# A change to a kernel

A Trainium2 kernel in Tile. Each change is traced through the code before it is run; then its result is given, and at the end why.

## The inputs

From the reference program:

~~~python
D_MODEL = 2048
BATCH = 1
SEQ = 256
DEPTH = 2
GRID_W = 64
CTX_LEN = 256
MIX = D_MODEL
N_MIXERS = 4
BR = MIX // N_MIXERS
S5_GSIZE = 16
S5_GROUPS = BR // S5_GSIZE
S5_STATE = 64
HY_ORDER = 2
HY_EMB = 33
HY_BANDS = (HY_EMB - 1) // 2
HY_FFN = 64
HY_SHORT = 3
HY_FAST_DECAY = 0.3
HY_SLOW_DECAY = 1.5
HY_TARGET = 1e-2
RET_HEADS = 4
RET_DK = BR // RET_HEADS
RET_DV = BR // RET_HEADS
RET_CHUNK = 128
GLA_HEADS = 4
GLA_KW = BR // 2
GLA_DK = GLA_KW // GLA_HEADS
GLA_DV = BR // GLA_HEADS
GLA_LR = 16
GLA_TAU = 16.0
GLA_CHUNK = 64
ROPE_BASE = 10000.0
EPS = 1e-6
SEGMENTS = (
    ('s5_u', BR), ('s5_g', BR),
    ('hy_x', 3 * BR), ('hy_g', BR),
    ('ret_q', RET_HEADS * RET_DK), ('ret_k', RET_HEADS * RET_DK), ('ret_v', BR), ('ret_g', BR),
    ('gla_q', GLA_KW), ('gla_k', GLA_KW), ('gla_v', BR), ('gla_lr', 2 * GLA_LR), ('gla_g', BR),
)
SEG_NAMES = tuple(name for name, _ in SEGMENTS)
IN_W = sum(size for _, size in SEGMENTS)
F32 = jnp.float32
~~~

The reference program's inputs, by name, type and shape:

~~~text
x: float32 [1, 256, 2048]
c: float32 [1, 2048]
ctx: float32 [1, 256, 2048]
c_ctx: float32 [2048]
norm_w: float32 [2, 2048]
ada_w: float32 [2, 2048, 6144]
ada_b: float32 [2, 6144]
w_in: float32 [2, 2048, 6688]
w_out: float32 [2, 2048, 2048]
s5_a_re: float32 [2, 2, 32, 64]
s5_a_im: float32 [2, 2, 32, 64]
s5_log_dt: float32 [2, 2, 32]
s5_b_re: float32 [2, 2, 32, 64, 16]
s5_b_im: float32 [2, 2, 32, 64, 16]
s5_c_re: float32 [2, 2, 32, 16, 64]
s5_c_im: float32 [2, 2, 32, 16, 64]
s5_d: float32 [2, 512]
s5_glu_w: float32 [2, 512, 512]
s5_glu_b: float32 [2, 512]
hy_conv_w: float32 [2, 3, 1536]
hy_conv_b: float32 [2, 1536]
hy_w1: float32 [2, 33, 64]
hy_b1: float32 [2, 64]
hy_f1: float32 [2, 64]
hy_w2: float32 [2, 64, 64]
hy_b2: float32 [2, 64]
hy_f2: float32 [2, 64]
hy_w3: float32 [2, 64, 64]
hy_b3: float32 [2, 64]
hy_f3: float32 [2, 64]
hy_w4: float32 [2, 64, 2048]
hy_bias: float32 [2, 2, 512]
ret_norm_w: float32 [2, 512]
gla_gate_w: float32 [2, 2, 16, 256]
gla_gate_b: float32 [2, 2, 256]
gla_norm_w: float32 [2, 512]
final_norm_w: float32 [2048]
~~~

## The kernel

This version passes the check below. Parts that the changes do not touch are left out, as marked.

~~~python
import math
from contextlib import ExitStack
import numpy as np
import concourse.bass as bass
import concourse.tile as tile
from concourse import mybir
from concourse._compat import with_exitstack
F32 = mybir.dt.float32
F32R = mybir.dt.float32r
I32 = mybir.dt.int32
AF = mybir.ActivationFunctionType
OP = mybir.AluOpType
PSUM = bass.MemoryType.PSUM
DRAM = bass.MemoryType.DRAM
D = 2048
KT = D // 128
IN_W = 6688
LC = 256
T = 512
OFF = {'s5_u': 0, 's5_g': 512, 'hy_x': 1024, 'hy_g': 2560, 'ret_q': 3072, 'ret_k': 3584, 'ret_v': 4096,
       'ret_g': 4608, 'gla_q': 5120, 'gla_k': 5376, 'gla_v': 5632, 'gla_lr': 6144, 'gla_g': 6176}
EPS = 1e-6
MAGIC = 12582912.0
# ... lines 24 to 28 left out
PI = float(np.nextafter(np.float32(math.pi), np.float32(0)))
# ... lines 30 to 38 left out
    cs, cd = np.cos(a) + np.sin(a), np.cos(a) - np.sin(a)
# ... lines 40 to 52 left out
    wp = 2.0 * math.pi * np.arange(256, dtype=f8)[:, None] / 256
# ... lines 54 to 71 left out
    ac = pos[:, None] * (10000.0 ** (-np.arange(64, dtype=f8) / 64))
    ang = np.concatenate([ac, al], 0).T
    c['rope'] = np.stack([np.concatenate([np.cos(ang)] * 2, 0), np.concatenate([-np.sin(ang), np.sin(ang)], 0)], 1)
    sm = np.ones((128, 512))
# ... lines 76 to 87 left out
STAGES = (0, 1, 2, 4, 6, 8)
GRP, GRP0 = 4, 4
ENG = {'p': 'pp', 'm': 'pv', 'v': 'vv'}
HOW = 'tvtvtvtv'
CS = 4
QS = 0
EV = 'ss'
POOLW = 4
ELENG0 = 'pv'
ELF = 9
EG = (3, 9)
MARK = lambda label: None
LAST = ['']
def mark(label):
    LAST[0] = label
    MARK(label)
class Net:
    def __init__(self, ctx, tc, I, C):
        self.tc, self.nc, self.I, self.C = tc, tc.nc, I, C
        nc = tc.nc
        self.kp = ctx.enter_context(tc.tile_pool(name="kp", bufs=1))
        self.sm = ctx.enter_context(tc.tile_pool(name="sm", bufs=2))
        self.tp = ctx.enter_context(tc.tile_pool(name="tp", bufs=2))
        self.ps = ctx.enter_context(tc.tile_pool(name="ps", bufs=4, space=PSUM))
        self.dr = ctx.enter_context(tc.tile_pool(name="dr", bufs=2, space=DRAM))
        self.wp = ctx.enter_context(tc.tile_pool(name="wp", bufs=4))
        self.acp = ctx.enter_context(tc.tile_pool(name="acp", bufs=4))
        self.hp = ctx.enter_context(tc.tile_pool(name="hp", bufs=32))
        kp = self.kp
        self.K = {}
        t = kp.tile([128, 400], F32, name="c_kc")
        nc.scalar.dma_start(t, C['kc'])
        self.K.update(ident=t[:, :128], ones=t[:, 128:256], qidx=t[:, 256:320], mdiag=t[:, 320:336],
                      ones1=t[:, 336:400].rearrange("p (v m) -> p v m", v=2))
        self.eps = kp.tile([128, 1], F32, name="eps")
        nc.vector.memset(self.eps, EPS)
        self.hpi = kp.tile([128, 1], F32, name="hpi")
# ... lines 125 to 128 left out
        self.cur = 'A'
    def t2(self):
        return self.tp.tile([128, 512], F32, name="m" + self.cur, tag="m" + self.cur, bufs=NM[self.cur])
    def trt(self):
        return self.tp.tile([128, 512], F32, name="tr", tag="tr", bufs=NTR)
    def hs(self, dt=F32R):
        return self.hp.tile([128, 512], dt, name="hs", tag="hs", bufs=32)
    def const2(self, ap):
        t = self.t2()
        n = 1
        for d in ap.shape[1:]:
            n *= d
        v = t[:ap.shape[0], :n]
        if len(ap.shape) > 2:
            ap = ap.rearrange("p a b -> p (a b)")
        self.nc.scalar.dma_start(v, ap)
        return v
    def pm(self):
        return self.ps.tile([128, 512], F32, name="p" + self.cur, tag="p" + self.cur, bufs=2)
    def pj(self):
        return self.ps.tile([128, 512], F32, name="pj", tag="pj", bufs=3)
    def cp(self, out, in_, eng='s'):
        if eng == 's':
            self.nc.scalar.copy(out, in_)
        elif eng == 'v':
            self.nc.vector.tensor_copy(out, in_)
        else:
            self.nc.gpsimd.tensor_copy(out, in_)
    def tt(self, out, a, b, op, eng='v'):
        (self.nc.vector if eng == 'v' else self.nc.gpsimd).tensor_tensor(out, a, b, op=op)
    def mul(self, out, a, b, eng='v'):
        self.tt(out, a, b, OP.mult, eng)
    def add(self, out, a, b, eng='v'):
        self.tt(out, a, b, OP.add, eng)
    def sub(self, out, a, b, eng='v'):
        self.tt(out, a, b, OP.subtract, eng)
    def stt(self, out, in0, scalar, in1, op0=OP.mult, op1=OP.add):
        self.nc.vector.scalar_tensor_tensor(out, in0, scalar, in1, op0=op0, op1=op1)
    def mm(self, out, lhsT, rhs, start=True, stop=True):
        self.nc.tensor.matmul(out, lhsT, rhs, start=start, stop=stop)
    def tr(self, out, in_):
        p = in_.shape[0]
        self.nc.tensor.transpose(out, in_, self.K['ident'][:p, :p])
    def reduce_2pi(self, r, x, n):
        nc = self.nc
        nc.vector.tensor_scalar(n, x, 1.0 / (2 * math.pi), MAGIC, op0=OP.mult, op1=OP.add)
        nc.vector.tensor_scalar(n, n, MAGIC, None, op0=OP.subtract)
        self.stt(r, n, -C1, x)
        self.stt(r, n, -C2, r)
        self.stt(r, n, -C3, r)
        nc.vector.tensor_scalar(r, r, PI, -PI, op0=OP.min, op1=OP.max)
    def exp_acc(self, out, x, n, r, ni):
# ... lines 181 to 194 left out
        self.stt(out, out, 1.0, ni.bitcast(F32), op0=OP.add, op1=OP.mult)
    def rsqrt_mean(self, r, ss, n, c0=0, g=1):
        r, ss = (x.rearrange("p (g c) -> p g c", g=g)[:, :, c0:] for x in (r, ss))
        self.nc.scalar.activation(r, ss, AF.Sqrt, bias=self.eps[:r.shape[0]], scale=1.0 / n)
        self.nc.vector.reciprocal(r, r)
    VEC = {'norm_w': (0, 16), 'glu_b': (16, 4), 'conv_w': (20, 36), 'conv_b': (56, 12), 'hy_bias': (68, 8),
           'ret_norm': (76, 4), 'gla_norm': (80, 4), 'gate_b': (84, 4)}
    def vectors(self, i):
        nc, I = self.nc, self.I
# ... lines 204 to 212 left out
        v = self.sm.tile([128, 88], F32, name="vec")
        self.cp(v, p[:, :88], 'v')
        return v
    def gla(self, i, v, qd, kd_, vd, lrs, lat_only, y_cb):
        mark(f'gla{i}')
        nc, K = self.nc, self.K
# ... lines 219 to 232 left out
        lo = 256 if lat_only else 0
        gbo = self.VEC['gate_b'][0]
        for ct in range(2):
# ... lines 236 to 243 left out
            QS, KS, QI, SLOT = {}, {}, {}, {}
            for d in range(2):
# ... lines 246 to 271 left out
                dec = self.sm.tile([128, 8], F32, name="dec")
# ... lines 273 to 283 left out
                S = [self.t2(), self.t2()]
# ... lines 285 to 303 left out
            ss = self.sm.tile([128, 8], F32, name="gss")
# ... lines 305 to 337 left out
    def norm_part(self, po, o, ss):
        j = self.sm.tile([128, 128], F32, name="junk")
        self.nc.scalar.activation(j, po, AF.Square, accum_out=ss)
        self.cp(o, po)
    def norm_out(self, o, r, lo, h, y_cb):
        p = self.pm()
        for n, x in enumerate(o):
            self.nc.vector.tensor_scalar(x, x, r[:, n:n + 1], None, op0=OP.mult)
            self.tr(p[:, lo + n * 128:lo + (n + 1) * 128], x)
        y_cb(h, p)
    def ret(self, qd, kd, vd, lat_only, y_cb):
# ... lines 349 to 355 left out
        for h in range(4):
# ... lines 357 to 381 left out
            ss = self.sm.tile([128, 4], F32, name="rss")
# ... lines 383 to 401 left out
    def hy_filters(self, i):
        nc, I, K = self.nc, self.I, self.K
        mark(f'hyf{i}')
        sv = self.sm.tile([128, 6], F32, name="hyv", bufs=1)
# ... lines 406 to 428 left out
        return h
    def hy_kf(self, i, kfd):
        nc, I, K = self.nc, self.I, self.K
        mark(f'hykf{i}')
# ... lines 433 to 483 left out
    def hy_conv(self, v, ct, p, lat_only):
        nc = self.nc
        wo, bo = self.VEC['conv_w'][0], self.VEC['conv_b'][0]
        w = [v[:, wo + j * 12 + ct:wo + j * 12 + ct + 1] for j in range(3)]
        x = self.trt()
        n = 256 if lat_only else 512
        nc.scalar.activation(x[:, :n], p[:, :n], AF.Identity, bias=v[:, bo + ct:bo + ct + 1], scale=w[1])
        xs, pv = (a[:, :n].rearrange("p (s t) -> p s t", t=256) for a in (x, p))
        self.stt(xs[:, :, 1:], pv[:, :, :-1], w[0], xs[:, :, 1:])
        self.stt(xs[:, :, :-1], pv[:, :, 1:], w[2], xs[:, :, :-1])
        return x
    def hyena(self, i, v, kfd, xd, lat_only, y_cb):
        mark(f'hyena{i}')
        nc = self.nc
        ns = 1 if lat_only else 2
# ... lines 499 to 506 left out
        for o in range(2):
            for s in range(ns):
# ... lines 509 to 522 left out
                Y = {}
# ... lines 524 to 565 left out
    def cmul(self, orr, oi, ar, ai, br, bi, t1, t2, eng=('v', 'v')):
        e0, e1 = eng
        self.mul(orr, ar, br, e0)
        self.mul(t1, ai, bi, e0)
        self.sub(orr, orr, t1, e0)
        self.mul(oi, ar, bi, e1)
        self.mul(t2, ai, br, e1)
        self.add(oi, oi, t2, e1)
    def s5_params(self, i):
        mark(f's5par{i}')
        nc, I, K = self.nc, self.I, self.K
        P = {}
# ... lines 578 to 581 left out
        ld = self.sm.tile([32, 2], F32, name="s5ld", bufs=1)
# ... lines 583 to 589 left out
        a_re, a_im, dt, lam, mag, th, r, n, sn, cs, den, t1, co_re, co_im, nr, t8 = (sa[:, k] for k in range(16))
        prm = self.sm.tile([128, 2, 32], F32, name="s5prm", bufs=1)
# ... lines 592 to 605 left out
        nc.scalar.activation(cs, t1, AF.Sin, scale=-1.0, bias=self.hpi)
# ... lines 607 to 630 left out
        py, px = (self.t2().rearrange("p (r g t) -> p r g t", r=2, t=8) for _ in range(2))
        lo, hi = slice(0, 64), slice(64, 128)
# ... lines 633 to 638 left out
        P.update(px=px, py=py, ph=ph, rho=rho)
# ... lines 640 to 644 left out
        cbr = self.sm.tile([128, 33, 16], F32, name="cbr", bufs=1)
        cbi = self.sm.tile([128, 33, 16], F32, name="cbi", bufs=1)
# ... lines 647 to 653 left out
        dq = self.sm.tile([128, 8], F32, name="s5d", bufs=1)
# ... lines 655 to 674 left out
    def s5_gen(self, i, P, hb):
        mark(f's5gen{i}')
        nc, K = self.nc, self.K
# ... lines 678 to 716 left out
        kd = self.dr.tile([128, 240], F32, name="kd")
        nc.sync.dma_start(kd, kc[:, :240])
        M = self.t2()
# ... lines 720 to 731 left out
        ang, cs = t1[:, :256], t1[:, 256:]
# ... lines 733 to 738 left out
        nc.scalar.activation(cs, ang, AF.Sin, scale=-1.0, bias=self.hpi)
# ... lines 740 to 771 left out
        lo, hi = slice(0, 64), slice(64, 128)
# ... lines 773 to 778 left out
        py = self.pm()
        q0 = 32 if lat_only else 0
        nq = 64 - q0
# ... lines 782 to 795 left out
    def s5_store_u(self, ud):
        def f(ct, p):
            x = self.trt()
            self.cp(x.rearrange("p (t q) -> p t q", t=8)[:, ::-1], p.rearrange("p (q t) -> p t q", t=8))
            self.nc.sync.dma_start(ud[ct * 8:(ct + 1) * 8].rearrange("g (i t) q -> (g i) (t q)", t=8), x)
        return f
    def s5_mix(self, i, P, v, ud, lat_only, y_cb):
        nc, I = self.nc, self.I
        nq = 32 if lat_only else 64
        yd = self.dr.tile([32, 128, nq], F32, name=f"yd{i}", bufs=1)
        for b in range(4):
            U = self.t2()
            nc.sync.dma_start(U.rearrange("p (g q) -> p g q", g=8), ud[b * 8:(b + 1) * 8].rearrange("g p q -> p g q"))
            y = self.t2()
            for h in range(2):
                G = P.pop('G0', None) or self.s5_gen(i, P, 2 * b + h)
                self.s5_run(U[:, h * 256:(h + 1) * 256], G, lat_only, y[:, h * 4 * nq:(h + 1) * 4 * nq])
            nc.sync.dma_start(yd[b * 8:(b + 1) * 8].rearrange("g p q -> p g q"), y[:, :8 * nq].rearrange("p (g q) -> p g q", g=8))
        mark(f's5glu{i}')
        g = []
        n = 8 * nq
        gb = self.VEC['glu_b'][0]
        for ct in range(4):
            y = self.t2()
            nc.sync.dma_start(y[:, :n], yd[ct * 8:(ct + 1) * 8].rearrange("g (o t) q -> (g o) (t q)", t=8))
            nc.scalar.activation(y[:, :n], y[:, :n], AF.Gelu_apprx_tanh)
            g.append(y)
        w = []
        for k in range(4):
            x = self.t2()
            nc.sync.dma_start(x, I['s5_glu_w'][i, k * 128:(k + 1) * 128])
            w.append(x)
        for ct in range(4):
            p = self.pm()
            for k in range(4):
                self.mm(p[:, :n], w[k][:, ct * 128:(ct + 1) * 128], g[k][:, :n], start=k == 0, stop=k == 3)
            s = self.t2()
            nc.scalar.activation(s[:, :n], p[:, :n], AF.Sigmoid, bias=v[:, gb + ct:gb + ct + 1])
            o = self.t2()
            tq = lambda x: x[:, :n].rearrange("p (t q) -> p t q", t=8)
            self.mul(o[:, :n].rearrange("p (q t) -> p t q", t=8), tq(g[ct]), tq(s))
            y_cb(ct, o)
    def s5_test(self, i, v, u_src, lat_only, wo):
        ud = self.dr.tile([32, 128, 64], F32, name="ud")
        for ct in range(4):
# ... lines 841 to 843 left out
            self.s5_store_u(ud)(ct, p)
        def cb(ct, o):
            p = self.pm()
            lo = 256 if lat_only else 0
            self.cp(p[:, lo:], o[:, :512 - lo])
            wo(ct, p)
        P = self.s5_params(i)
        self.s5_mix(i, P, v, ud, lat_only, cb)
    def split(self, hi, lo, x, eng='v'):
        self.nc.scalar.copy(hi, x)
        self.sub(lo, x, hi.bitcast(F32), eng)
    def raw(self):
        return self.wp.tile([128, 2, 272], F32, name="raw", tag="raw", bufs=NRAW)
    def whl(self, tag):
        return self.wp.tile([128, 2, 272], F32R, name=tag, tag=tag, bufs=NHL)
    def wpart(self, src, r0, c0, w, step=True, keep=False):
        raw = self.raw()[:, :, :w]
        self.nc.sync.dma_start(raw, src[r0:r0 + 256, c0:c0 + w].rearrange("(k p) c -> p k c", p=128))
        if keep:
            hi, lo = (self.tp.tile([128, 2, 256], F32R, name="m" + t, tag="m" + t, bufs=NM[t])[:, :, :w] for t in 'AB')
        else:
            hi, lo = self.whl('whi')[:, :, :w], self.whl('wlo')[:, :, :w]
        self.nw += 1
        self.split(hi, lo, raw, 'g' if step and self.nw % POOLW == 0 else 'v')
        if step:
            self.due += self.rate
            n = int(self.due)
            self.due -= n
            self.step(n)
        return hi, lo
    def step(self, n=1):
        lab = LAST[0]
        for _ in range(n):
            next(self.bg, None)
        mark(lab)
    def proj_part(self, W, kq, c0, ps, t0, first, last, step=True):
        hi, lo = self.wpart(W, kq * 256, c0, 256, step)
        for j in range(2):
            cs = slice(j * 128, (j + 1) * 128)
            o = ps[j][:, t0:]
            for k in range(2):
                xh, xl = self.hh[kq * 2 + k][:, t0:], self.hl[kq * 2 + k][:, t0:]
                self.mm(o, hi[:, k, cs], xh, start=first and k == 0, stop=False)
                self.mm(o, hi[:, k, cs], xl, start=False, stop=False)
                self.mm(o, lo[:, k, cs], xh, start=False, stop=last and k == 1)
    def proj_t(self, W, c0, ncol, t0, cb, step=True):
        mark(f'pt{int(t0 > 0)}@{c0}')
        for a in range(0, ncol, 256):
            ps = [self.pj(), self.pj()]
            for kq in range(8):
                self.proj_part(W, kq, c0 + a, ps, t0, kq == 0, kq == 7, step)
            for j in range(2):
                cb(a // 128 + j, ps[j])
    def proj_wide(self, W, c0, cb, steps):
        mark(f'pw@{c0}')
        self.cur, cur = 'B', self.cur
        ps = [self.pj(), self.pj(), self.pm(), self.pm()]
        self.cur = cur
        for kq in range(8):
            for a in range(2):
                self.proj_part(W, kq, c0 + a * 256, ps[2 * a:2 * a + 2], 0, kq == 0, kq == 7, False)
                self.step(steps)
        for j in range(4):
            cb(j, ps[j])
    def proj_n(self, W, c0, w, toks, cb, banks=None, order=range(8), step=True, keep=False):
        mark(f'pn{len(toks)}@{c0}')
        per = 1 if keep else 512 // w
        banks = [b() for b in banks or [self.pj] * (-(-len(toks) // per))]
        parts = {}
        def part(nq):
            if nq not in parts:
                parts[nq] = self.wpart(W, order[nq] * 256, c0, w, step, keep)
            return parts[nq]
        def block(nq, n):
            hi, lo = part(nq)
            tk = slice(toks[n] * 128, (toks[n] + 1) * 128)
            o = banks[n // per][:, n % per * w:(n % per + 1) * w]
            for k in range(2):
                kk = order[nq] * 2 + k
                mm = lambda a, b, start, stop: self.nc.tensor.matmul(o, a, b, start=start, stop=stop, skip_group_check=per > 1)
                mm(self.hh[kk][:, tk], hi[:, k], nq == 0 and k == 0 and n % per == 0, False)
                mm(self.hh[kk][:, tk], lo[:, k], False, False)
                mm(self.hl[kk][:, tk], hi[:, k], False, nq == 7 and k == 1)
        out = lambda n: cb(toks[n], banks[n // per][:, n % per * w:(n % per + 1) * w])
        if keep:
            for n in range(len(toks)):
                for nq in range(8):
                    block(nq, n)
                out(n)
            return
        for nq in range(8):
            for n in range(len(toks)):
                block(nq, n)
        for n in range(len(toks)):
            out(n)
    def silu_c(self):
        nc = self.nc
        sc = self.kp.tile([128, KT, 32], F32, name="sc")
        nc.vector.memset(sc, 0.0)
        c2 = self.kp.tile([128, 2, KT], F32, name="c2")
        nc.sync.dma_start(c2[:, 0], self.I['c'].rearrange("b (p k) -> p (b k)", k=KT))
        nc.sync.dma_start(c2[:, 1], self.I['c_ctx'].rearrange("(p k) -> p k", k=KT))
        nc.scalar.activation(sc[:, :, 0:2], c2.rearrange("p v k -> p k v"), AF.Silu)
        self.sc = sc
    def ada(self, i, cols, n, group, done):
        nc = self.nc
        w = n // 2
        p = self.ps.tile([128, 512], F32, name="pa", tag="pa", bufs=1)[:, :w]
        src = self.I['ada_w'][i].rearrange("(p k) c -> p k c", k=KT)
        wl = min(n, 512)
        nk = 512 // wl
        loads = [(k, s, a) for k in range(0, KT, nk) for s in range(2) for a in range(0, n, wl)]
        todo = []
        for m, (k, s, a) in enumerate(loads):
            mark(f'ada{i}')
            x = self.raw().rearrange("p a b -> p (a b)")[:, :512].rearrange("p (k c) -> p k c", k=nk)
            nc.sync.dma_start(x, src[:, k:k + nk, cols[s] + a:cols[s] + a + wl])
            for dk in range(nk):
                for b in range(0, wl, w):
                    todo.append((2 * s + (a + b) // w, k + dk, x[:, dk, b:b + w]))
            if (m + 1) % group == 0:
                for j, kk, xx in todo:
                    self.mm(p[j * 32:(j + 1) * 32], self.sc[:, kk], xx, start=kk == 0, stop=kk == KT - 1)
                todo = []
            if m < len(loads) - 1:
                yield
        r = self.sm.tile([128, 256], F32, name="adr", bufs=1)[:, :w]
        self.cp(r, p)
        done(r)
        yield
    def ada_cols(self, r, adab, k0, m):
        n = r.shape[1] // 128
        p = self.ps.tile([128, 512], F32, name="pa", tag="pa", bufs=1)
        for s in range(n):
            self.tr(p[:, s * 128:(s + 1) * 128], r[:, s * 128:(s + 1) * 128])
        pv = p[:, :n * 128].rearrange("p (s j w) -> p j s w", s=n, w=32)
        for sec in range(2):
            b = adab[:, sec * 16 + k0:sec * 16 + k0 + 2 * n].rearrange("p (j s) -> p j s", s=n)[:, :, :, None].to_broadcast([128, 2, n, 2])
            mv = m[:, sec, k0:k0 + 2 * n].rearrange("p (j s) v -> p j s v", s=n)
            self.add(mv, pv[:, 2 * sec:2 * sec + 2, :, 0:2], b)
    def ada_feat(self, i, f0, n, m, adab, group=GRP):
        return self.ada(i, (f0, 2048 + f0), n, group, lambda r: self.ada_cols(r, adab, f0 // 128, m))
    def ada_el(self, i, cols, nv, done, eng):
        nc = self.nc
        src = self.I['ada_w'][i].rearrange("(p k) c -> p k c", k=KT)
        p = None
        todo, acc = [], {}
        def take():
            nonlocal p
            s, k, x = todo.pop(0)
            mark(f'ada{i}')
            for v in range(nv):
                if k == 0:
                    acc[s, v] = self.acp.tile([128, 512], F32, name="acc", tag="acc", bufs=NACC)
# ... lines 998 to 1007 left out
        def total(s):
            nonlocal p
            mark(f'ada{i}')
            if s == 0:
                p = self.ps.tile([128, 512], F32, name="pa", tag="pa", bufs=1)[:, :256]
            for v in range(nv):
                for a in range(2):
                    j = 2 * s + a
                    self.mm(p[j * 32:(j + 1) * 32], self.K['ones1'][:, v], acc[s, v][:, a * 256:(a + 1) * 256],
                            start=v == 0, stop=v == nv - 1)
        for s in range(2):
            for k in range(KT):
# ... lines 1020 to 1023 left out
                if len(todo) > ELAG:
                    take()
                if s == 1 and k == ELAG + TLAG - 1:
                    total(0)
                yield
        while todo:
            take()
        for _ in range(TLAG):
            yield
        total(1)
        r = self.sm.tile([128, 256], F32, name="adr", bufs=1)[:, :256]
        self.cp(r, p)
        done(r)
        yield
    def ada_feat_el(self, i, f0, m, adab, eng):
        return self.ada_el(i, (f0, 2048 + f0), 2, lambda r: self.ada_cols(r, adab, f0 // 128, m), eng)
    def ada_gate(self, i, how):
        def done(a):
            def f(r):
                self.nc.sync.dma_start(self.gd[i][:, a], r)
            return f
        for a in range(2):
            cols = (4096 + a * 1024, 4608 + a * 1024)
            yield from self.ada(i, cols, 512, GRP, done(a)) if how[a] == 't' else self.ada_el(i, cols, 2 - i, done(a), ENG[how[a]])
    def gate_row(self, i, v, j):
        nc = self.nc
        x, b = self.t2(), self.t2()
        for b_ in range(2):
            nc.sync.dma_start(x[:, b_ * 256:(b_ + 1) * 256], self.gd[i][(2 * (j % 2) + b_) * 32 + v, j // 2].partition_broadcast(128))
        nc.sync.dma_start(b, self.I['ada_b'][i, 4096 + j * 512:4096 + (j + 1) * 512].partition_broadcast(128))
        self.add(x, x, b, 'g')
        return x
    def adab_cols(self, i):
        rows = self.t2()[:48, :128]
        self.nc.gpsimd.dma_start(rows, self.I['ada_b'][i].rearrange("(n p) -> n p", p=128))
        p = self.pm()
        self.tr(p[:, :48], rows)
        b = self.sm.tile([128, 48], F32, name="adab")
        self.cp(b, p[:, :48], 'v')
        return b
    def sumsq(self, ss, n, x):
        j = self.trt()[:, :x.shape[1]]
        self.nc.scalar.activation(j, x, AF.Square, accum_out=ss[:, n:n + 1])
    def rstd(self, ss):
        nt = ss.shape[1]
        s = self.sm.tile([128, 4], F32, name="xs1")[:, :nt]
        self.nc.vector.reduce_sum(s, ss, axis=mybir.AxisListType.X)
        r = self.sm.tile([128, 4], F32, name="xrs")[:, :nt]
        self.rsqrt_mean(r, s, D)
        return r
    def rrow(self, rs):
        p = self.pm()
        for t in range(4):
            d = self.sm.tile([128, 128], F32, name="junk")
            self.nc.vector.tensor_scalar(d, self.K['ident'], rs[:, t:t + 1], None, op0=OP.mult)
            self.mm(p[:, t * 128:(t + 1) * 128], self.K['ones'], d)
        x = self.t2()
        self.cp(x, p)
        return x
    def warm_sqrt(self, ss):
        j = self.sm.tile([128, 1], F32, name="warm")
        self.nc.scalar.activation(j, ss[:, ss.shape[1] - 1, 6:7], AF.Sqrt, bias=self.eps, scale=1.0 / D)
    def make_h(self, k, x, m, vec, rrow):
        mark('makeh')
        nc = self.nc
        a = self.sm.tile([128, 2], F32, name="acol", bufs=4)
        self.stt(a, m[:, 1, k], 1.0, vec[:, k:k + 1].to_broadcast([128, 2]), op0=OP.add, op1=OP.mult)
        f = self.trt()
        halves = ((1, slice(0, 256)), (0, slice(256, 512)))
        for v, ts in halves:
            self.stt(f[:, ts], x[:, ts], a[:, v:v + 1], rrow[:, ts], op0=OP.mult, op1=OP.mult)
        hi, lo = self.hs(), self.hs()
        for v, ts in halves:
            b = m[:, 0, k, v:v + 1]
            nc.scalar.activation(hi[:, ts], f[:, ts], AF.Identity, bias=b)
            self.stt(lo[:, ts], f[:, ts], b, hi[:, ts].bitcast(F32), op0=OP.add, op1=OP.subtract)
        self.hh.append(hi)
        self.hl.append(lo)
    def y_put(self, lat):
        lo = 256 if lat else 0
        self.ys = self.dr.tile([16, 128, 512], F32, name="ys")
        def put(k, x):
            self.nc.sync.dma_start(self.ys[k, :, :512 - lo], x[:, :512 - lo])
        def y_from_psum(base):
            def f(h, p):
                x = self.t2()
                self.cp(x[:, lo:], p[:, lo:])
                put(base + h, x[:, lo:])
            return f
        return put, y_from_psum
    def spill(self, dst, t0, scale=None):
        def f(j, p):
            x = self.trt()
            if scale:
                self.nc.scalar.mul(x[:, t0:], p[:, t0:], scale)
            else:
                self.cp(x[:, t0:], p[:, t0:], EV[j % 2])
            self.nc.sync.dma_start(dst[j * 128:(j + 1) * 128, t0:], x[:, t0:])
        return f
    def spill_n(self, dst, c0, w):
        def f(t, p):
            x = self.trt()
            self.cp(x[:, :w], p[:, :w], EV[t % 2])
            self.nc.sync.dma_start(dst[t * 128:(t + 1) * 128, c0:c0 + w], x[:, :w])
        return f
    def dram(self, name, a, b):
        return self.dr.tile([a, b], F32, name=name)
    def qk_units(self, lat):
        lo = 256 if lat else 0
        self.ud, self.gq, self.gk = self.dr.tile([32, 128, 64], F32, name="ud"), self.dram("gq", 256, 512), self.dram("gk", 256, 512)
        self.rq, self.rk = self.dram("rq", 512, 512), self.dram("rk", 512, 512)
        return [('s5_u', 512, 0, self.s5_store_u(self.ud)), ('gla_q', 256, lo, self.spill(self.gq, lo, 0.125)),
                ('gla_k', 256, 0, self.spill(self.gk, 0)), ('ret_q', 512, lo, self.spill(self.rq, lo)),
                ('ret_k', 512, 0, self.spill(self.rk, 0))]
    def layer0_qk(self, xT, m, adab, vec, rrow, between):
        W = self.I['w_in'][0]
        units = [(OFF[n] + a, a // 128, cb) for n, w, _, cb in self.qk_units(False) for a in range(0, w, 256)]
        part = {}
        bounds = STAGES
        stage = lambda f: self.ada_feat(0, bounds[f] * 256, (bounds[f + 1] - bounds[f]) * 256, m, adab, 1 if f == 0 else GRP0) \
            if f < ELF else self.ada_feat_el(0, bounds[f] * 256, m, adab, ELENG0)
        for _ in stage(0):
            pass
        last = len(bounds) - 2
        for f in range(last + 1):
            kqs = range(bounds[f], bounds[f + 1])
            for k in range(2 * kqs[0], 2 * kqs[-1] + 2):
                self.make_h(k, xT[k], m, vec, rrow)
            steps = 0
            if f < last:
                self.bg = stage(f + 1)
                steps = (bounds[f + 2] - bounds[f + 1]) * 16 // (len(units) * len(kqs)) + 1
            between(f)
            for n, (c0, j0, cb) in enumerate(units):
                bank = self.pj if n % 2 == 0 else self.pm
                self.cur = 'B'
                ps = [bank(), bank()]
                mark(f'qk{f}')
                for kq in kqs:
                    self.proj_part(W, kq, c0, ps, 0, kq == kqs[0], kq == kqs[-1], False)
                    self.step(steps)
                for j in range(2):
                    if f == 0:
                        part[n, j] = self.t2()
                        self.cp(part[n, j], ps[j])
                    else:
                        self.add(part[n, j], part[n, j], ps[j])
                    if f == last:
                        cb(j0 + j, part[n, j])
            for _ in self.bg:
                pass
    def layer(self, i, vec, P, kfd, before_gates):
        nc, I = self.nc, self.I
        lat = i == 1
        W = I['w_in'][i]
        lo = 256 if lat else 0
        n = 512 - lo
        ctx_t = (0, 1, 2, 3)
        put, y_from_psum = self.y_put(lat)
        if lat:
            units = self.qk_units(lat)
            proj = lambda k: self.proj_t(W, OFF[units[k][0]], *units[k][1:], step=k >= QS)
            self.proj_wide(W, OFF[units[0][0]], units[0][3], 2)
        self.cur = 'A'
        self.s5_mix(i, P, vec, self.ud, lat, put)
        if lat:
            proj(1)
            proj(2)
        vd = self.dram("gv", 512, 512)
        lrs = {}
        def ev(t, p):
            x = self.trt()
            self.cp(x[:, :240], p[:, :240])
            nc.sync.dma_start(vd[t * 128:(t + 1) * 128, 272:], x[:, :240])
            x = self.sm.tile([128, 32], F32, name="lrn", bufs=4)
            self.cp(x, p[:, 240:272], 'v')
            lrs[t] = x
        self.cur = 'B'
        banks = [self.pj, self.pj, self.pj, self.pm]
        self.proj_n(W, OFF['gla_v'], 272, ctx_t, self.spill_n(vd, 0, 272), banks)
        self.proj_n(W, OFF['gla_v'] + 272, 272, ctx_t, ev, banks)
        self.gla(i, vec, self.gq, self.gk, vd, lrs, lat, y_from_psum(12))
        if lat:
            proj(3)
            proj(4)
        vd = self.dram("rv", 512, 512)
        for a in range(2):
            self.proj_n(W, OFF['ret_v'] + a * 256, 256, ctx_t, self.spill_n(vd, a * 256, 256))
        self.cur = 'A'
        self.ret(self.rq, self.rk, vd, lat, y_from_psum(8))
        xd = self.dram("hx", 1536, 512)
        def hx(j, p):
            x = self.hy_conv(vec, j, p[:, lo:], lat)
            nc.sync.dma_start(xd[j * 128:(j + 1) * 128, :n], x[:, :n])
        self.proj_t(W, OFF['hy_x'], 1536, lo, hx)
        sd = self.dr.tile([16, 128, 512], F32, name="sd")
        def silu(b):
            def f(j, p):
                x = self.trt()
                nc.scalar.activation(x[:, lo:], p[:, lo:], AF.Silu)
                nc.sync.dma_start(sd[b + j, :, :n], x[:, lo:])
            return f
        for j in GATED:
            self.proj_t(W, OFF[j], 512, lo, silu(GATES[j][0]))
        self.cur = 'B'
        self.hyena(i, vec, kfd, xd, lat, lambda ct, o: put(4 + ct, o))
        self.cur = 'A'
        before_gates()
        y = {}
        def gated(k, nv, s):
            o = y[k] = self.t2()
            o = o[:, :n]
            nc.sync.dma_start(o, self.ys[k, :, :n])
            if nv is None:
                self.mul(o, o, s)
            else:
                c = self.VEC[nv][0] + k % 4
                self.stt(o, o, vec[:, c:c + 1], s, op1=OP.mult)
        for j in GATED:
            b, nv = GATES[j]
            for k in range(b, b + 4):
                cur, self.cur = self.cur, 'B'
                s = self.t2()[:, :n]
                self.cur = cur
                nc.sync.dma_start(s, sd[k, :, :n])
                gated(k, nv, s)
        def gate(j):
            b, nv = GATES[j]
            def f(k, p):
                s = self.trt()
                nc.scalar.activation(s[:, :n], p[:, lo:], AF.Silu)
                gated(b + k, nv, s[:, :n])
            return f
        for j in ('s5_g', 'gla_g', 'ret_g', 'hy_g'):
            if j not in GATED:
                self.proj_t(W, OFF[j], 512, lo, gate(j))
        mark(f'ysplit{i}')
        self.hh, self.hl = [None] * 16, [None] * 16
        for k in (0, 1, 2, 3, 12, 13, 14, 15, 8, 9, 10, 11, 4, 5, 6, 7):
            hi, l_ = self.hs(), self.hs()
            self.split(hi[:, :n], l_[:, :n], y[k][:, :n])
            self.hh[k], self.hl[k] = hi, l_
    WKQ = (0, 1, 6, 7, 4, 5, 2, 3)
    def w_out(self, i, c, toks, t0, x, gt, ss, step=True, done=None):
        cs = slice(c % 2 * 256, (c % 2 + 1) * 256)
        mark(f'wout{i}')
        def res(t, p):
            xx = x(t, c // 2)[:, cs]
            j = self.trt()[:, :256]
            self.mul(j, p[:, :256], gt[1 if t + t0 < 2 else 0][:, cs])
            self.add(xx, xx, j, 'v' if c == 7 else 'g')
            self.sumsq(ss[:, t], c, xx)
            if done:
                done(t)
        self.proj_n(self.I['w_out'][i], c * 256, 256, toks, res, order=self.WKQ, step=step, keep=bool(done))
    def run(self, out):
        nc, I, tc = self.nc, self.I, self.tc
        self.gd = [self.dr.tile([128, 2, 256], F32, name=f"gd{i}", bufs=1) for i in range(2)]
        kfd = [self.dr.tile([2, 2, 2, 128, 512], F32, name=f"kfd{i}", bufs=1) for i in range(2)]
        x1d = self.dr.tile([256, 2048], F32, name="x1d", bufs=1)
        src = lambda t: I['ctx'][0, t * 128:(t + 1) * 128] if t < 2 else I['x'][0, (t - 2) * 128:(t - 1) * 128]
        self.silu_c()
        self.cur = 'B'
        rows = [[None] * 4 for _ in range(4)]
        for c in range(4):
            for t in range(4):
                rows[t][c] = self.t2()
                nc.sync.dma_start(rows[t][c], src(t)[:, c * 512:(c + 1) * 512])
        self.cur = 'A'
        vec, adab = [self.vectors(0)], [self.adab_cols(0)]
        m = [self.sm.tile([128, 2, 16, 2], F32, name=f"mod{i}", bufs=1) for i in range(2)]
        hk = self.hy_kf(0, kfd[0])
        ss = self.sm.tile([128, 4, 8], F32, name="xss")
        for c in range(4):
            for t in range(4):
                self.sumsq(ss[:, t], c, rows[t][c])
        rrow = self.rrow(self.rstd(ss[:, :, :4]))
        self.cur = 'B'
        xT = []
        for k in range(KT):
            p = self.pm()
            for t in range(4):
                self.tr(p[:, t * 128:(t + 1) * 128], rows[t][k // 4][:, (k % 4) * 128:(k % 4 + 1) * 128])
            x = self.hs(F32)
            self.cp(x, p, 's' if k % 2 else 'v')
            xT.append(x)
        self.hh, self.hl = [], []
        Ps = {}
        def between(f):
            self.cur = 'A'
            if f == 1:
                for _ in hk:
                    pass
            if f == 1:
                Ps[0] = self.s5_params(0)
            if f == EG[0]:
                Ps[0]['G0'] = self.s5_gen(0, Ps[0], 0)
        self.layer0_qk(xT, m[0], adab[0], vec[0], rrow, between)
        vec.append(self.vectors(1))
        adab.append(self.adab_cols(1))
        gm = self.kp.tile([128, 2, 64], I32, name="c_gmask")
        nc.scalar.dma_start(gm, self.C['gmask'])
        self.K['gmask'] = gm
        def background():
            yield from self.ada_gate(0, HOW[0:2])
            for q in range(4):
                h = HOW[2 + q]
                if h == 't':
                    yield from self.ada_feat(1, q * 512, 512, m[1], adab[1])
                else:
                    yield from self.ada_feat_el(1, q * 512, m[1], adab[1], ENG[h])
        self.bg = background()
        nxt = {}
        self.layer(0, vec[0], Ps[0], kfd[0], lambda: nxt.update({v: self.gate_row(0, v, 0) for v in (1, 0)}))
        x1, xT = {}, []
        def x0(t, c):
            if (t, c) not in x1:
                cur, self.cur = self.cur, 'B'
                x1[t, c] = self.t2()
                self.cur = cur
                nc.sync.dma_start(x1[t, c], src(t)[:, c * 512:(c + 1) * 512])
            return x1[t, c]
        ss = self.sm.tile([128, 4, 8], F32, name="xss")
        for c in range(8):
            self.cur = 'A'
            if c % 2 == 0:
                gt, nxt = nxt, {v: self.gate_row(0, v, c // 2 + 1) for v in (1, 0)} if c < 6 else None
            if c == 7:
                self.warm_sqrt(ss)
            self.w_out(0, c, range(4), 0, x0, gt, ss, c < CS)
            if c % 2:
                for t in (2, 3):
                    nc.sync.dma_start(x1d[(t - 2) * 128:(t - 1) * 128, c // 2 * 512:(c // 2 + 1) * 512], x1[t, c // 2])
            self.cur = 'B'
            for k in (2 * c, 2 * c + 1):
                p = self.pm()
                for t in range(4):
                    self.tr(p[:, t * 128:(t + 1) * 128], x1[t, k // 4][:, (k % 4) * 128:(k % 4 + 1) * 128])
                x = self.t2()
                self.cp(x, p, 's' if k % 2 else 'v')
                xT.append(x)
            self.cur = 'A'
            if c == 0:
                hk = self.hy_kf(1, kfd[1])
            if c < 3:
                next(hk)
            if c == 3:
                Ps[1] = self.s5_params(1)
            if c == EG[1]:
                Ps[1]['G0'] = self.s5_gen(1, Ps[1], 0)
        rrow = self.rrow(self.rstd(ss))
        self.hh, self.hl = [], []
        for k in range(KT):
            self.make_h(k, xT[k], m[1], vec[1], rrow)
        nxt = {}
        self.rate = RATE1
        for _ in self.bg:
            pass
        self.bg = self.ada_gate(1, HOW[6:8])
        self.layer(1, vec[1], Ps[1], kfd[1], lambda: nxt.update({0: self.gate_row(1, 0, 0)}))
        x2 = {}
        def xl(t, c):
            if (t, c) not in x2:
                cur, self.cur = self.cur, 'B'
                x2[t, c] = self.t2()
                self.cur = cur
                nc.sync.dma_start(x2[t, c], x1d[t * 128:(t + 1) * 128, c * 512:(c + 1) * 512])
            return x2[t, c]
        ss = self.sm.tile([128, 2, 8], F32, name="xs2")
        for c in range(8):
            if c == 7:
                self.warm_sqrt(ss)
            if c % 2 == 0:
                gt, nxt = nxt, {0: self.gate_row(1, 0, c // 2 + 1)} if c < 6 else None
                fw = self.t2()
                nc.scalar.dma_start(fw, I['final_norm_w'][c // 2 * 512:(c // 2 + 1) * 512].partition_broadcast(128))
            cs = slice(c % 2 * 256, (c % 2 + 1) * 256)
            def done(t):
                xx = x2[t, 3][:, cs]
                self.mul(xx, xx, fw[:, cs])
                mark('final')
                r = self.rstd(ss[:, t:t + 1])
                for q in range(4):
                    x = x2[t, q]
                    if t == 0:
                        nc.gpsimd.tensor_scalar(x, x, r, 0.0, op0=OP.mult, op1=OP.add)
                    elif q % 2:
                        nc.scalar.mul(x, x, r)
                    else:
                        nc.vector.tensor_scalar(x, x, r, None, op0=OP.mult)
                    (nc.scalar if q % 2 and t else nc.sync).dma_start(out[0, t * 128:(t + 1) * 128, q * 512:(q + 1) * 512], x)
            self.w_out(1, c, range(2), 2, xl, gt, ss, c < 6, done if c == 7 else None)
            if c < 7:
                for t in range(2):
                    xx = x2[t, c // 2][:, cs]
                    self.mul(xx, xx, fw[:, cs], 'g')
@with_exitstack
def tile_kernel(ctx: ExitStack, tc: tile.TileContext, I, C, out):
    N = Net(ctx, tc, I, C)
    N.run(out)
NM = {'A': 18, 'B': 18}
NTR, NRAW, NHL = 4, 9, 6
GATES = {'s5_g': (0, None), 'gla_g': (12, 'gla_norm'), 'ret_g': (8, 'ret_norm'), 'hy_g': (4, None)}
GATED = ('s5_g',)
ELAG = 2
NACC, TLAG, NPRD = 2, 1, 1
RATE, RATE1 = 1.2, 1.2
def kernel(**inputs):
    import concourse.bacc as _bacc
    from concourse.bass_utils import run_bass_kernel_spmd as _run
    nc = _bacc.Bacc("TRN2", target_bir_lowering=False, num_devices=1)
    arrays, I, C = {}, {}, {}
    for pre, src, dst in (("in_", inputs, I), ("const_", constants(), C)):
        for name, a in src.items():
            a = np.ascontiguousarray(a)
            arrays[f"{pre}{name}_dram"] = a
            dst[name] = nc.dram_tensor(f"{pre}{name}_dram", a.shape, mybir.dt.from_np(a.dtype), kind="ExternalInput").ap()
    out = nc.dram_tensor("out_0_dram", (1, 256, D), F32, kind="ExternalOutput").ap()
# ... lines 1442 to 1446 left out
~~~

## The check

Each version is built for the chip and then run in the instruction-level simulator with its race detector on. The run must end, and the outputs must be finite and agree with the reference within bounds. A version can fail by a data race, a semaphore race, a deadlock, NaN or inf, wrong values, a read of memory that it has not written, or a refusal by the build. The simulator fills memory that was never written with NaN and refuses most reads of bytes that still belong to an earlier tile. Tile gives a tile its slot at its first write; tiles of one tag take their slots in the order in which the code first writes them, while other ready work may be reordered; a deadlock over slots is found when the kernel is built. The race detector takes semaphore waits and drains, with what follows from them, as order. Queue order serves between TensorE's matmuls and transposes, except in the row-tile case below; on another engine it does not order a compute instruction's write after an earlier compute instruction's read, whatever the distance. It also counts as data races, when nothing orders them, two engines on one PSUM bank and 32-partition quadrant, reads included; two matmuls from different row tiles of one tiling mode into one bank and quadrant; and two Pool instructions in which different Q7 cores both read or both write the same 16 partitions, the cores being counted from each operand's start partition. A wait on an engine's compute instruction covers its earlier compute instructions. Most reads of SBUF or PSUM bytes last written under another tensor's name are refused, padding included.

## Change 1, to the kernel above

~~~diff
--- before.py
+++ after.py
@@ -894,25 +894,46 @@
                 self.proj_part(W, kq, c0 + a, ps, t0, kq == 0, kq == 7, step)
             for j in range(2):
                 cb(a // 128 + j, ps[j])
-    def proj_wide(self, W, c0, cb, steps):
+    def proj_wide(self, W, c0, cb, steps, before):
         mark(f'pw@{c0}')
         self.cur, cur = 'B', self.cur
         ps = [self.pj(), self.pj(), self.pm(), self.pm()]
         self.cur = cur
         for kq in range(8):
+            before(kq)
             for a in range(2):
                 self.proj_part(W, kq, c0 + a * 256, ps[2 * a:2 * a + 2], 0, kq == 0, kq == 7, False)
                 self.step(steps)
         for j in range(4):
             cb(j, ps[j])
-    def proj_n(self, W, c0, w, toks, cb, banks=None, order=range(8), step=True, keep=False):
+    def proj_lat(self, W, units, steps, before):
+        mark('plat')
+        ps = [self.pj() for _ in units]
+        for kq in range(8):
+            before(kq)
+            for (c0, j0, cb), p in zip(units, ps):
+                hi, lo = self.wpart(W, kq * 256, c0, 256, False)
+                for j in range(2):
+                    cs = slice(j * 128, (j + 1) * 128)
+                    o = p[:, j * 256:(j + 1) * 256]
+                    mm = lambda a, b, start, stop: self.nc.tensor.matmul(o, a, b, start=start, stop=stop, skip_group_check=True)
+                    for k in range(2):
+                        xh, xl = self.hh[kq * 2 + k][:, 256:], self.hl[kq * 2 + k][:, 256:]
+                        mm(hi[:, k, cs], xh, kq == 0 and k == 0 and j == 0, False)
+                        mm(hi[:, k, cs], xl, False, False)
+                        mm(lo[:, k, cs], xh, False, kq == 7 and k == 1)
+                self.step(steps)
+        for (c0, j0, cb), p in zip(units, ps):
+            for j in range(2):
+                cb(j0 + j, p[:, j * 256:(j + 1) * 256])
+    def proj_n(self, W, c0, w, toks, cb, banks=None, order=range(8), step=True, keep=False, half=None):
         mark(f'pn{len(toks)}@{c0}')
         per = 1 if keep else 512 // w
         banks = [b() for b in banks or [self.pj] * (-(-len(toks) // per))]
         parts = {}
         def part(nq):
             if nq not in parts:
-                parts[nq] = self.wpart(W, order[nq] * 256, c0, w, step, keep)
+                parts[nq] = self.wpart(W, order[nq] * 256, c0, w, step, keep or half is not None and nq < 2)
             return parts[nq]
         def block(nq, n):
             hi, lo = part(nq)
@@ -931,11 +952,15 @@
                     block(nq, n)
                 out(n)
             return
-        for nq in range(8):
-            for n in range(len(toks)):
-                block(nq, n)
-        for n in range(len(toks)):
-            out(n)
+        groups = [range(len(toks))] if half is None else [range(0, 2), range(2, 4)]
+        for ns in groups:
+            for nq in range(8):
+                for n in ns:
+                    block(nq, n)
+            for n in ns:
+                out(n)
+            if half:
+                half(ns[0] // 2)
     def silu_c(self):
         nc = self.nc
         sc = self.kp.tile([128, KT, 32], F32, name="sc")
@@ -1080,6 +1105,30 @@
         x = self.t2()
         self.cp(x, p)
         return x
+    def rrow_part(self, x, ts, rs):
+        n = ts.stop - ts.start
+        p = self.pm()
+        for t in range(n // 128):
+            d = self.sm.tile([128, 128], F32, name="junk")
+            self.nc.vector.tensor_scalar(d, self.K['ident'], rs[:, t:t + 1], None, op0=OP.mult)
+            self.mm(p[:, t * 128:(t + 1) * 128], self.K['ones'], d)
+        self.cp(x[:, ts], p[:, :n])
+    def acols(self, m, vec):
+        a = self.sm.tile([128, 16, 2], F32, name="acols", bufs=1)
+        self.stt(a, m[:, 1], 1.0, vec[:, 0:16, None].to_broadcast([128, 16, 2]), op0=OP.add, op1=OP.mult)
+        return a
+    def make_h_part(self, k, x, m, acols, rrow, v, ts):
+        mark('makeh')
+        f = self.trt()
+        f = f[:, ts]
+        self.stt(f, x[:, ts], acols[:, k, v:v + 1], rrow[:, ts], op0=OP.mult, op1=OP.mult)
+        if len(self.hh) <= k:
+            self.hh.append(self.hs())
+            self.hl.append(self.hs())
+        hi, lo = self.hh[k][:, ts], self.hl[k][:, ts]
+        b = m[:, 0, k, v:v + 1]
+        self.nc.scalar.activation(hi, f, AF.Identity, bias=b)
+        self.stt(lo, f, b, hi.bitcast(F32), op0=OP.add, op1=OP.subtract)
     def warm_sqrt(self, ss):
         j = self.sm.tile([128, 1], F32, name="warm")
         self.nc.scalar.activation(j, ss[:, ss.shape[1] - 1, 6:7], AF.Sqrt, bias=self.eps, scale=1.0 / D)
@@ -1114,10 +1163,11 @@
     def spill(self, dst, t0, scale=None):
         def f(j, p):
             x = self.trt()
+            p = p[:, p.shape[1] - (512 - t0):]
             if scale:
-                self.nc.scalar.mul(x[:, t0:], p[:, t0:], scale)
+                self.nc.scalar.mul(x[:, t0:], p, scale)
             else:
-                self.cp(x[:, t0:], p[:, t0:], EV[j % 2])
+                self.cp(x[:, t0:], p, EV[j % 2])
             self.nc.sync.dma_start(dst[j * 128:(j + 1) * 128, t0:], x[:, t0:])
         return f
     def spill_n(self, dst, c0, w):
@@ -1172,7 +1222,7 @@
                         cb(j0 + j, part[n, j])
             for _ in self.bg:
                 pass
-    def layer(self, i, vec, P, kfd, before_gates):
+    def layer(self, i, vec, P, kfd, before_gates, before_lat=None, before_ctx=None):
         nc, I = self.nc, self.I
         lat = i == 1
         W = I['w_in'][i]
@@ -1183,11 +1233,12 @@
         if lat:
             units = self.qk_units(lat)
             proj = lambda k: self.proj_t(W, OFF[units[k][0]], *units[k][1:], step=k >= QS)
-            self.proj_wide(W, OFF[units[0][0]], units[0][3], 2)
+            self.proj_lat(W, [(OFF[units[n][0]] + a, a // 128, units[n][3]) for n in (1, 3) for a in range(0, units[n][1], 256)],
+                          0, before_lat)
+            self.proj_wide(W, OFF[units[0][0]], units[0][3], 2, before_ctx)
         self.cur = 'A'
         self.s5_mix(i, P, vec, self.ud, lat, put)
         if lat:
-            proj(1)
             proj(2)
         vd = self.dram("gv", 512, 512)
         lrs = {}
@@ -1204,7 +1255,6 @@
         self.proj_n(W, OFF['gla_v'] + 272, 272, ctx_t, ev, banks)
         self.gla(i, vec, self.gq, self.gk, vd, lrs, lat, y_from_psum(12))
         if lat:
-            proj(3)
             proj(4)
         vd = self.dram("rv", 512, 512)
         for a in range(2):
@@ -1264,7 +1314,7 @@
             self.split(hi[:, :n], l_[:, :n], y[k][:, :n])
             self.hh[k], self.hl[k] = hi, l_
     WKQ = (0, 1, 6, 7, 4, 5, 2, 3)
-    def w_out(self, i, c, toks, t0, x, gt, ss, step=True, done=None):
+    def w_out(self, i, c, toks, t0, x, gt, ss, step=True, done=None, half=None):
         cs = slice(c % 2 * 256, (c % 2 + 1) * 256)
         mark(f'wout{i}')
         def res(t, p):
@@ -1275,7 +1325,7 @@
             self.sumsq(ss[:, t], c, xx)
             if done:
                 done(t)
-        self.proj_n(self.I['w_out'][i], c * 256, 256, toks, res, order=self.WKQ, step=step, keep=bool(done))
+        self.proj_n(self.I['w_out'][i], c * 256, 256, toks, res, order=self.WKQ, step=step, keep=bool(done), half=half)
     def run(self, out):
         nc, I, tc = self.nc, self.I, self.tc
         self.gd = [self.dr.tile([128, 2, 256], F32, name=f"gd{i}", bufs=1) for i in range(2)]
@@ -1350,6 +1400,7 @@
                 gt, nxt = nxt, {v: self.gate_row(0, v, c // 2 + 1) for v in (1, 0)} if c < 6 else None
             if c == 7:
                 self.warm_sqrt(ss)
+                break
             self.w_out(0, c, range(4), 0, x0, gt, ss, c < CS)
             if c % 2:
                 for t in (2, 3):
@@ -1371,16 +1422,41 @@
                 Ps[1] = self.s5_params(1)
             if c == EG[1]:
                 Ps[1]['G0'] = self.s5_gen(1, Ps[1], 0)
-        rrow = self.rrow(self.rstd(ss))
+        sl = (slice(256, 512), slice(0, 256))
+        self.cur = 'A'
+        rrow = self.t2()
+        ac = self.acols(m[1], vec[1])
+        def half(h):
+            toks = (2, 3) if h == 0 else (0, 1)
+            if h == 0:
+                for t in toks:
+                    nc.sync.dma_start(x1d[(t - 2) * 128:(t - 1) * 128, 1536:2048], x1[t, 3])
+            self.cur = 'B'
+            for k in (14, 15):
+                p = self.pm()
+                for n, t in enumerate(toks):
+                    self.tr(p[:, n * 128:(n + 1) * 128], x1[t, 3][:, (k % 4) * 128:(k % 4 + 1) * 128])
+                if h == 0:
+                    self.cur = 'A'
+                    xT.append(self.t2())
+                    self.cur = 'B'
+                self.cp(xT[k][:, sl[h]], p[:, :256], 's' if k % 2 else 'v')
+            self.rrow_part(rrow, sl[h], self.rstd(ss[:, toks[0]:toks[1] + 1]))
+            self.cur = 'A'
+        self.w_out(0, 7, (2, 3, 0, 1), 0, x0, gt, ss, False, half=half)
         self.hh, self.hl = [], []
-        for k in range(KT):
-            self.make_h(k, xT[k], m[1], vec[1], rrow)
+        def before(h):
+            def f(kq):
+                for k in (2 * kq, 2 * kq + 1):
+                    self.make_h_part(k, xT[k], m[1], ac, rrow, 1 - h, sl[h])
+            return f
         nxt = {}
         self.rate = RATE1
         for _ in self.bg:
             pass
         self.bg = self.ada_gate(1, HOW[6:8])
-        self.layer(1, vec[1], Ps[1], kfd[1], lambda: nxt.update({0: self.gate_row(1, 0, 0)}))
+        self.layer(1, vec[1], Ps[1], kfd[1], lambda: nxt.update({0: self.gate_row(1, 0, 0)}),
+                   before(0), before(1))
         x2 = {}
         def xl(t, c):
             if (t, c) not in x2:
~~~

### Trace

1. The diff in its order.
- `proj_wide` gains `before`, called once per kq.
- `proj_lat` is new: one `pj` bank per 256-column unit, its two 256-wide halves holding j=0 and j=1.
- `proj_n` gains `half`. Parts nq 0 and 1 take the keep tiles (tags `mA` and `mB`), and tokens run in two groups.
- `rrow_part`, `acols` and `make_h_part` are new (tags `junk`, `acols`, `tr`, `hs`, PSUM through `pm`).
- `spill` takes the last 512-t0 columns of p.
- `layer` puts gla_q and ret_q in `proj_lat`, and drops `proj(1)` and `proj(3)`.
- `w_out` passes `half` through.
- `run` breaks at c==7, then does c=7 with tokens (2,3,0,1) and transposes k=14,15 inside `half`. `xT[14]`, `xT[15]` and `rrow` are now `mA`.

2. `proj_lat` banks. Units are n=1 (gla_q, 256 wide: one) and n=3 (ret_q, 512 wide: two). That is three `pj()` tiles against `bufs=3`. `proj_wide` then needs two `pj` and two `pB`, and the callbacks of `proj_lat` precede it and release the banks. Nothing later is needed for those callbacks, so no cycle arises here.

3. `proj_lat` flags. Could the missing start for j=1 leave stale sums? For kq=0, k=0, j=0 the start flag is set; the Trainium skill's PSUM page says such a matmul clears the bits over the whole 2 KiB bank in the quadrants written. The first j=1 matmul (columns 256 to 511) finds its bits clear and overwrites. All outputs span 128 partitions, and TensorE matmuls stay in program order by its TensorE page. Sums are right for kq=0, 3 and 7 alike.

4. `spill` shapes. From `proj_lat`, p has 256 columns and t0=256, so the slice starts at 256-256=0. From `proj_t` with t0=0 and 512 columns it starts at 0. From `layer0_qk`, also t0=0, the slice is whole. x[:, t0:] and p agree in width each time.

5. `make_h_part`. `before(0)` gives v=1 and slice 256:512; `before(1)` gives v=0 and slice 0:256. The old `halves` pairs v=1 with 0:256 and v=0 with 256:512, so the mapping needs care: `self.make_h_part(k, xT[k], m[1], ac, rrow, 1 - h, sl[h])` has 1-h = 1 for h=0? The inner call uses the h of `before(h)`: h=0 gives v=1 with `sl[0]` = 256:512.

6. Step 5 puts that against `halves = ((1, slice(0, 256)), (0, slice(256, 512)))`. v=1 there belongs to columns 0:256, which are context tokens (`src(t)` is ctx for t<2), and `silu_c` puts `c_ctx` at index 1. In the changed code the latent columns 256:512 get v=1, the context modulation, and columns 0:256 get v=0. That would feed swapped shift and scale into layer 1: finite but wrong values, if the run gets that far. The finding stands for ranking.

7. `hs` slots. The first half appends hi and lo for each k: 32 tiles with `bufs=32`. The 32 of layer 0's y split are last read by the c=7 matmuls, before these in code. The second half reuses the same tiles at the other columns, read only after `before_ctx` writes them. No slot trouble there.

8. Now the c=7 weight parts. `parts[nq] = self.wpart(W, order[nq] * 256, c0, w, step, keep or half is not None and nq < 2)`: nq=0,1 are kept, and `for t in 'AB'` gives hi in `mA` and lo in `mB`. Parts 2 to 7 take six `whi` and six `wlo` against NHL=6, all live into group 2. That fits exactly, because the earlier parts of c=6 drain without help from c=7.

9. Is there room in `mB`? NM['B'] is 18. Its holders by loop trip:
- After each c<7, two `xT` tiles are made with `self.cur = 'B'` and `self.t2()`: c=0 gives k=0,1; c=3 gives k=6,7; c=6 gives k=12,13. That is 14 tiles. They are read next by `make_h_part`.
- `x0` makes `x1[t, c // 2]` in `mB`, four tiles per pair of c. `x1[t,2]` is last used by the transposes and x1d stores of c=5, so it goes free.
- At c=6, `x1[0..3, 3]` are written: four live tiles.
So before c=7 there are 12 + 4 = 16, and after the copies of k=12,13 there are 14 + 4 = 18.

10. The lo of part nq=0 is thus first written when `mB` is full; nq=1 wants one more again. Who can release a slot?
- `x1[t,3]`: its remaining accesses are `self.add(xx, xx, j, ...)` of c=7, the `sumsq`, the x1d stores, the transposes of k=14,15. The add needs `p`, the c=7 matmuls, and block(0, n) reads `lo[:, k]` of part 0, the very tile waiting.
- `xT[0..13]`: released after `make_h_part` reads both column halves. Those reads take `rrow`, written by `rrow_part` from `self.rstd(ss[...])`, which sums the c=7 column of `ss`, hence the same matmuls.
So the subtract into lo waits for a slot, the slots wait for matmuls, and the matmuls wait for lo.

11. Can reordering open it? Tiles of a tag are first written in code order: `x1[.,3]`, then xT[12], xT[13], then lo of nq=0. Nothing can move the lo ahead, and the 14 `xT` and four `x1[t,3]` tiles have no other last reader. Before the change c=7 used `whi`/`wlo` for all parts, and its k=14 copy could wait for `x1[t,3]` to be freed by transposes into the two `pB` banks. The move of `xT[14]`, `xT[15]` and `rrow` to `mA` does not help, since only 14 `xT` tiles were counted.

12. Does an unseen holder change the count? `hy_kf`, `s5_params` and the gate rows run under 'A'; left-out lines could only add holders. The count in step 9 rests on printed lines alone. The layer-1 use of keep has only eight `x2` tiles in `mB`, a different case.

13. Remaining places: `acols` makes [128,16,2] from `m[:, 1]` and a broadcast `vec[:, 0:16, None]`; VectorE with all operands in SBUF. `rrow_part` writes both halves of `rrow` before the corresponding reads. `rstd` slices 2:4 and 0:2 match `rs[:, t]` for t=0,1. `reduce_sum` has every one of the eight columns written by c=7.

14. Weighing. Step 6 re-checked in terms of h: `before(0)` has 1-h=1 on the latent columns, against v=0 in the old code, so wrong values would follow in a run. The slot cycle of steps 9 to 11 is met earlier: the builder finds it on every schedule, with 18 of 18 `mB` slots held by tiles whose release depends on the 19th. Forecast: the build reports a deadlock over slots in `mB` at c=7 of layer 0's `w_out`.

Verdict before the run: it deadlocks (chance of passing: 3 in 100).

### Result

The version deadlocked.

~~~text
DeadlockException: Deadlock detected!
Tile whi_12137 (needed by I-12139, InstTensorCopy from kernel.py::853) is waiting for a slot of tag 'whi' (without tag= or offset=, a tile's tag is its name) of pool 'wp' (bufs=6); all of that tag's slots are held by whi_11846, whi_11864, whi_11882, whi_11900, whi_11918, whi_11936.
Tile raw_12285 (needed by I-12286, InstDMACopy from kernel.py::861) is waiting for a slot of tag 'raw' (without tag= or offset=, a tile's tag is its name) of pool 'wp' (bufs=9); all of that tag's slots are held by raw_11808, raw_11826, raw_12135, raw_12153, raw_12171, raw_12201, raw_12219, raw_12237, raw_12267.
Tile mB_11811 (needed by I-11813, InstTensorTensor from kernel.py::158) is waiting for a slot of tag 'mB' (without tag= or offset=, a tile's tag is its name) of pool 'tp' (bufs=18); all of that tag's slots are held by mB_10044, mB_10051, mB_10438, mB_10445, mB_10774, mB_10781, mB_11230, mB_11237, mB_11508, mB_11515, mB_11759, mB_11766, mB_11773, mB_11780, mB_11792, mB_11799, mB_9653, mB_9660.
If the tiles on a line above must be live at the same time, raise bufs= for their tag or give some of them another tag.
  line 1518, in kernel: with tile.TileContext(nc, schedule_with_timeline_sim=True) as tc:
~~~

## Trying a fix

Steps 9 to 11 found this slot cycle: `mB_11811`, awaited by the VectorE subtract `I-11813`, is the first kept lo, and all 18 `mB` slots are held. The `whi` and `raw` lines follow from it. Step 6's swapped modulation is a second fault: `1 - h` must become `h`. The repair takes kept lo parts from `mA`.

~~~diff
--- before.py
+++ after.py
@@ -861,5 +861,5 @@
         self.nc.sync.dma_start(raw, src[r0:r0 + 256, c0:c0 + w].rearrange("(k p) c -> p k c", p=128))
         if keep:
-            hi, lo = (self.tp.tile([128, 2, 256], F32R, name="m" + t, tag="m" + t, bufs=NM[t])[:, :, :w] for t in 'AB')
+            hi, lo = (self.tp.tile([128, 2, 256], F32R, name="m" + t, tag="m" + t, bufs=NM[t])[:, :, :w] for t in keep)
         else:
             hi, lo = self.whl('whi')[:, :, :w], self.whl('wlo')[:, :, :w]
@@ -934,5 +934,5 @@
         def part(nq):
             if nq not in parts:
-                parts[nq] = self.wpart(W, order[nq] * 256, c0, w, step, keep or half is not None and nq < 2)
+                parts[nq] = self.wpart(W, order[nq] * 256, c0, w, step, 'AA' if half is not None and nq < 2 else 'AB' if keep else '')
             return parts[nq]
         def block(nq, n):
@@ -1449,5 +1449,5 @@
             def f(kq):
                 for k in (2 * kq, 2 * kq + 1):
-                    self.make_h_part(k, xT[k], m[1], ac, rrow, 1 - h, sl[h])
+                    self.make_h_part(k, xT[k], m[1], ac, rrow, h, sl[h])
             return f
         nxt = {}
~~~

`mB` then stays at 14 `xT` and four `x1` tiles, with no further request before they drain. `mA` holds two gate rows, `px`, `py`, four kept parts, two `xT` and `rrow`: 11 of 18, plus whatever left-out lines of `s5_params` keep, which is the main risk. The final projection keeps its `AB` split. Index `h` gives latent columns v=0 and context columns v=1, as in `make_h`. Another fault hidden behind the deadlock remains possible. Chance of passing: 84 in 100.

The patched version passed the check.

The run confirms that the build finds a slot order and that the outputs agree; it used the simulator, not a chip. The patch cures both faults. It gives up no part of the change, but two more `mA` slots stay taken until the second token group's matmuls on those two parts are done. No run tested the `h` hunk alone, so the wrong values rest on the code. The forecast's open point about left-out lines of `s5_params` did not come true.

## Why change 1 failed

For the deadlock, one rule decides the case and comes from the stated check: tiles of one tag are first written in the order of the code, so no reordering can open a cycle in which every holder waits for the tile that asks. Before the change, layer 0's c=7 parts all came from `whl`, so no operand of those matmuls asked for an `mB` slot.

For the modulation, the rule is the index convention in the code: `silu_c` puts `c_ctx` at index 1, and `src(t)` puts the context tokens in columns 0 to 255. `make_h` kept the pairs together in `halves`, which protected them before the change.

On a chip. The build stops while the instructions are being ordered, so no program exists and nothing reaches a chip.

The trace in hindsight. The forecast was right, and steps 9 to 11 decided it. One detail is false: step 11 speaks of a move of `rrow` to `mA`, but `rrow` was there before the change, since `self.cur` was 'A' when `self.rrow` made it; the count of `mB` is not touched by this. Step 12's doubt about unseen holders is settled: the tile that waits is the first kept lo, `mB_11811`, and the ids of the 18 holders fit the 14 `xT` and four `x1[t,3]` tiles that the printed lines give. The second fault, of steps 5 and 6, is real by the code. The deciding steps rest on printed lines only.

To carry over. When a change moves a tile into a shared tag, count that tag's live tiles at its first write. If the slots are full, check whether one of them can be released without the work that reads the new tile.
